# A change to a kernel

A Trainium2 kernel in raw Bass for eight cores. Each change is traced through the code before it is run; then its result is given, and at the end why.

## The inputs

From the reference program:

~~~python
D_MODEL = 1024
BATCH = 8
SEQ = 4096
DEPTH = 1
N_MEM = 256
GRID_W = 64
HEAD_DIM = 128
D_MIX = 2 * D_MODEL
A_WIDTH = D_MIX // 2
A_HEADS = A_WIDTH // HEAD_DIM
A_KV_HEADS = A_HEADS // 4
A_GROUP = A_HEADS // A_KV_HEADS
A_KV_WIDTH = A_KV_HEADS * HEAD_DIM
Q_BLOCK = 128
ROPE_AXIS_DIM = HEAD_DIM // 2
ROPE_THETA = 10000.0
B_WIDTH = D_MIX // 4
B_HEADS = B_WIDTH // HEAD_DIM
B_QKV_WIDTH = 3 * B_WIDTH
N_DIR = 2
CONV_K = 5
CHUNK = 64
M_WIDTH = D_MIX // 4
M_HEADS = M_WIDTH // HEAD_DIM
IN_WIDTHS = (A_WIDTH, A_KV_WIDTH, A_KV_WIDTH, B_QKV_WIDTH, N_DIR * B_HEADS, N_DIR * B_HEADS, M_WIDTH, D_MIX)
IN_WIDTH = A_WIDTH + 2 * A_KV_WIDTH + B_QKV_WIDTH + 2 * N_DIR * B_HEADS + M_WIDTH + D_MIX
EPS = 1e-6
def setup_inputs(seed: int = 0) -> dict:
    key = jax.random.key(seed)
    ks = jax.random.split(key, 16)
    f32 = jnp.float32
    nrm = lambda k, shp: jax.random.normal(k, shp, f32)
    dt = jnp.exp(jax.random.uniform(ks[8], (DEPTH, N_DIR, B_HEADS), f32, np.log(1e-3), np.log(1e-1)))
    return {
        "x": nrm(ks[0], (BATCH, SEQ, D_MODEL)),
        "mem": nrm(ks[1], (BATCH, N_MEM, D_MODEL)),
        "norm_pre_w": 1.0 + 0.02 * nrm(ks[2], (DEPTH, D_MODEL)),
        "w_in": nrm(ks[3], (DEPTH, D_MODEL, IN_WIDTH)) * D_MODEL ** -0.5,
        "q_norm_w": 1.0 + 0.02 * nrm(ks[4], (DEPTH, HEAD_DIM)),
        "k_norm_w": 1.0 + 0.02 * nrm(ks[5], (DEPTH, HEAD_DIM)),
        "conv_w": nrm(ks[6], (DEPTH, CONV_K, B_QKV_WIDTH)) * CONV_K ** -0.5,
        "a_log": jnp.log(jax.random.uniform(ks[7], (DEPTH, N_DIR, B_HEADS), f32, 1.0, 16.0)),
        "dt_bias": dt + jnp.log(-jnp.expm1(-dt)),
        "delta_norm_w": 1.0 + 0.02 * nrm(ks[9], (DEPTH, HEAD_DIM)),
        "mem_norm_w": 1.0 + 0.02 * nrm(ks[10], (DEPTH, D_MODEL)),
        "w_mem_kv": nrm(ks[11], (DEPTH, D_MODEL, 2 * M_WIDTH)) * D_MODEL ** -0.5,
        "w_out": nrm(ks[12], (DEPTH, D_MIX, D_MODEL)) * D_MIX ** -0.5,
        "norm_post_w": 1.0 + 0.02 * nrm(ks[13], (DEPTH, D_MODEL)),
    }
~~~

## The kernel

This version passes the check below. Parts that the changes do not touch are left out, as marked.

~~~python
import contextlib
import itertools
import math
import numpy as np
import concourse.bass as bass
import concourse.mybir as mybir
from concourse.bass_utils import run_bass_kernel_spmd
F32 = mybir.dt.float32
BF16 = mybir.dt.bfloat16
ALU = mybir.AluOpType
AF = mybir.ActivationFunctionType
AX = mybir.AxisListType
# ... lines 13 to 18 left out
def hs(h):
    return slice(h * 128, (h + 1) * 128)
def half(p):
    return slice(64 * p, 64 * p + 64)
def v4(a):
    return a.rearrange("p (h d) -> p h d", h=4)
class Ctx:
    def __init__(self, nc, top, SL):
        self.nc, self.top, self.SL = nc, top, SL
        self.NT, self.NB = SL // 128, SL // 512
        self.pe, self.act, self.dve, self.pool, self.sp = nc.tensor, nc.scalar, nc.vector, nc.gpsimd, nc.sync
        def din(name, shape, dt=F32):
            return nc.dram_tensor(name, shape, dt, kind="ExternalInput").ap()
        def dscr(name, shape, dt=BF16):
            return nc.dram_tensor(name, shape, dt, kind="Internal").ap()
# ... lines 34 to 46 left out
        self.rope_d = din("rope", [128, 2 * SL])
        self.cst_d = din("cst", [128, 7 * 128])
        self.msk_d = din("msk", [128, 5 * 64])
# ... lines 50 to 56 stand in the diff
        self.y_s = dscr("y_s", [SL, 1536])
        self.grow_s = dscr("grow_s", [2, 2, 2, self.NT, 256], F32)
        self.ps = top.enter_context(nc.psum_tensor("ps", [128, 8, 512], F32))
        self.cst = self.tile(top, "cst", [128, 7, 128], F32)
        self.msk = self.tile(top, "msk", [128, 5, 64], F32)
        self.identb = self.tile(top, "identb", [128, 128], BF16)
        self.onesb = self.tile(top, "onesb", [128, 128], BF16)
        self.bones = self.tile(top, "bones", [128, 128], BF16)
        self.cb = self.tile(top, "cb", [128, 4], F32)
        self.gates = self.tile(top, "gates", [128, self.NT, 16], F32)
        self.GC = self.tile(top, "GC", [128, 2, self.NT, 4, 1], F32)
        self.BETA = self.tile(top, "BETA", [128, 2, self.NT, 4, 1], F32)
        self.ETAIL = self.tile(top, "ETAIL", [128, 2, 2, self.NT, 4, 1], F32)
        self.EDC = self.tile(top, "EDC", [128, 2, 2, self.NT, 4, 1], F32)
    def tile(self, st, name, shape, dt):
        return st.enter_context(self.nc.sbuf_tensor("sb_" + name, shape, dt))
    def sem(self, name):
# ... lines 74 to 79 stand in the diff
    c.cst_done = cst_done
    sp.dma_start(out=c.cst[:], in_=c.cst_d.rearrange("p (a b) -> p a b", a=7)).then_inc(cst_in, 16)
    sp.dma_start(out=c.msk[:], in_=c.msk_d.rearrange("p (a b) -> p a b", a=5)).then_inc(cst_in, 16)
# ... lines 83 to 87 left out
    dve.tensor_copy(c.identb[:], c.cst[:, 0, :]).then_inc(cst_done, 1)
    dve.tensor_copy(c.onesb[:], c.cst[:, 1, :]).then_inc(cst_done, 1)
    dve.tensor_copy(c.bones[:], c.cst[:, 4, :]).then_inc(cst_done, 1)
    dve.wait_ge(cst_done, 3)
    c.nc.all_engine_barrier()
def stage_front(c, hT, wst, wbf):
    NT, NB, SL = c.NT, c.NB, c.SL
    pe, act, dve, pool, sp = c.pe, c.act, c.dve, c.pool, c.sp
    ps = c.ps
    with contextlib.ExitStack() as st:
        T = lambda name, shape, dt: c.tile(st, name, shape, dt)
        NX = 3
        xt = [T("xt%d" % i, [128, 1024], F32) for i in range(NX)]
# ... lines 101 to 103 left out
        npre = c.npre
        nw = T("nw", [128, 4], F32)
# ... lines 106 to 119 stand in the diff
        f_par, f_wq, f_wv, f_rope = S("f_par"), S("f_wq"), S("f_wv"), [S("f_rope0"), S("f_rope1")]
        f_mm, f_val, f_sum = S("f_mm"), S("f_val"), S("f_sum")
        f_sq, f_ln, f_rs, f_vc = S("f_sq"), S("f_ln"), S("f_rs"), S("f_vc")
        f_ra, f_uv, f_q = S("f_ra"), S("f_uv"), [S("f_q0"), S("f_q1")]
        q_out, v_out = [S("q_out0"), S("q_out1")], [S("v_out0"), S("v_out1")]
        g_mm, g_cp = c.g_mm, c.g_cp
        w_in_v = c.w_in.rearrange("(kc p) n -> p kc n", p=128)
        NU = 5 * NB
# ... lines 128 to 130 left out
        def sp_program():
            def load_x(t):
                if t >= NX:
                    sp.wait_ge(n_hb, t - NX + 1)
                sp.dma_start(out=xt[t % NX][:], in_=c.x[t * 128:(t + 1) * 128, :]).then_inc(x_in[t % NX], 16)
            def load_rope(tb):
                if tb >= 2:
                    sp.wait_ge(f_ra, 4 * 5 * (tb - 1))
                sp.dma_start(out=rope[tb % 2][:], in_=c.rope_d.rearrange("p (a t) -> p a t", a=2)[:, :, tb * 512:(tb + 1) * 512]
                             ).then_inc(f_rope[tb % 2], 16)
            def store_q(u):
                tb, pr = u // 5, u % 5
                for k in range(2):
                    sp.wait_ge(f_q[k], u + 1)
                for h in range(2):
                    dst = c.qT_s[pr // 2][:, (2 * (pr % 2) + h) * SL:(2 * (pr % 2) + h + 1) * SL] if pr < 4 else c.kT_s[h]
# ... lines 147 to 154 stand in the diff
            for t in range(NX, 6):
                load_x(t)
            for u in range(NU):
                tb, pr = u // 5, u % 5
                if pr == 1 and tb + 1 < NB:
                    load_rope(tb + 1)
# ... lines 161 to 165 left out
                if pr >= 1:
                    store_v(4 * tb + pr - 1)
            store_q(NU - 2)
            store_q(NU - 1)
            for i in range(2):
                sp.wait_ge(q_out[i], 32 * (NU // 2))
                sp.wait_ge(v_out[i], 16 * (NT // 2))
        def pool_program():
            pool.dma_start(out=npre[:, :, 0], in_=c.npre_d).then_inc(f_par, 16)
# ... lines 175 to 182 stand in the diff
                    pool.tensor_tensor(wq[:, :, 2 * pr + s, :].rearrange("p k (a m) -> p k a m", m=32), src,
                                       npre[:].unsqueeze(3).to_broadcast([128, 8, 4, 32]), ALU.mult).then_inc(f_wq, 1)
            pool.wait_ge(c.w_in_sem[0], 16)
# ... lines 186 to 191 stand in the diff
            cast(1, 3, 1, 256)
# ... lines 193 to 199 stand in the diff
                pool.dma_start(out=wst[i][:], in_=w_in_v[:, :, 1536 + 512 * i:2048 + 512 * i]).then_inc(c.w_in_sem[i], 16)
            def scale_v(u):
# ... lines 202 to 204 left out
                pool.tensor_tensor(qst[u % 2][:, 1], ra[u % 2][:, 1], rs[u % 2][:], ALU.mult).then_inc(f_q[1], 1)
            for u in range(NU):
                b = u % 2
                pool.wait_ge(f_ra, 4 * (u + 1))
                pool.tensor_tensor(ra[b][:, 0], ra[b][:, 0], ra[b][:, 2], ALU.subtract).then_inc(f_uv, 1)
                pool.tensor_tensor(ra[b][:, 1], ra[b][:, 1], ra[b][:, 3], ALU.add).then_inc(f_uv, 1)
# ... lines 211 to 213 left out
            pool.wait_ge(f_uv, 2 * NU)
            scale_v(NU - 1)
            for i in range(2):
                pool.wait_ge(c.w_in_sem[i], 32 + 16 * (1 - i))
                pool.tensor_tensor(wbf[i][:], wst[i][:], npre[:].to_broadcast([128, 8, 512]), ALU.mult).then_inc(c.w_bf, 1)
        def pe_program():
# ... lines 220 to 232 left out
            def values(t):
                if t == 0:
# ... lines 235 to 243 stand in the diff
                tb, pr = u // 5, u % 5
                if pr == 0:
                    pe.wait_ge(n_ev[0], 2 * (tb + 1))
                    pe.wait_ge(n_ev[1], 2 * (tb + 1))
                pe.wait_ge(f_wq, 2 * (pr + 1))
                for s in range(2):
                    if u >= 2:
                        pe.wait_ge(f_ra, 4 * (u - 2) + 2 * s + 2)
                    for kc in range(8):
                        i = pe.matmul(ps[:, bk(u, s), :], wq[:, kc, 2 * pr + s, :], hT[:, kc, tb * 512:(tb + 1) * 512],
                                      start=(kc == 0), stop=(kc == 7))
                    i.then_inc(f_mm, 1)
                if u >= 1:
# ... lines 257 to 275 stand in the diff
                act.activation(out=junk[:], in_=xt[t % NX][:], func=AF.Square, accum_out=ss[:, t, 0:1]).then_inc(n_ss, 1)
                act.wait_ge(n_ss, 3 * t + 1)
# ... lines 278 to 280 left out
            def evac(t):
                act.wait_ge(n_tr, t + 1)
                act.copy(*hTv(t)).then_inc(n_ev[0], 1)
            def root(u):
                act.wait_ge(f_sum, u + 1)
                if u >= 1:
# ... lines 287 to 296 stand in the diff
                    evac(t - 1)
            for t in range(4, 6):
                stats(t)
            for u in range(NU):
                tb, pr = u // 5, u % 5
# ... lines 302 to 307 left out
                    stats(tile_of(u) + 2)
                if u >= 1:
# ... lines 310 to 325 stand in the diff
                if t >= 2:
                    dve.wait_ge(n_tr, t - 1)
                dve.tensor_scalar(hb[t % 2][:], xt[t % NX][:], ss[:, t, 2:3], None, ALU.mult).then_inc(n_hb, 1)
# ... lines 329 to 331 left out
            def scale_u(u):
                dve.wait_ge(f_rs, u + 1)
                dve.wait_ge(f_uv, 2 * (u + 1))
# ... lines 335 to 347 stand in the diff
                wcol = nw[:, 0:2] if pr < 4 else nw[:, 2:4]
                if pr == 0:
                    dve.wait_ge(f_rope[tb % 2], 16 * (tb // 2 + 1))
# ... lines 351 to 353 left out
                for s in range(2):
                    dve.wait_ge(f_sq, 2 * u + s + 1)
                    for k in range(2):
                        dve.scalar_tensor_tensor(out=ra[b][:, (0, 3)[k] if s == 0 else (2, 1)[k]], in0=ps[:, bk(u, s), :],
                                                 scalar=wcol[:, s:s + 1], in1=rope[tb % 2][:, k if s == 0 else 1 - k],
                                                 op0=ALU.mult, op1=ALU.mult).then_inc(f_ra, 1)
# ... lines 360 to 373 left out
def stage_proj(c, hT, wst, wbf):
    NT, NB, SL = c.NT, c.NB, c.SL
    pe, act, dve, pool, sp = c.pe, c.act, c.dve, c.pool, c.sp
    ps = c.ps
    with contextlib.ExitStack() as st:
        T = lambda name, shape, dt: c.tile(st, name, shape, dt)
# ... lines 380 to 399 left out
        rec, pT, mq, yst = rsd[0], halves(rsd[1]) + halves(rsd[2]), halves(rsd[3]), halves(lnv[0])
        th = sl
        S = c.sem
# ... lines 403 to 406 left out
        npre, w_in_sem, w_bf, g_cp = c.npre, c.w_in_sem, c.w_bf, c.g_cp
# ... lines 408 to 422 left out
        w_in_v = c.w_in.rearrange("(kc p) n -> p kc n", p=128)
# ... lines 424 to 438 left out
        def pool_program():
# ... lines 440 to 459 left out
            for s in range(NBC):
                ct, tb = b_tile(s)
# ... lines 462 to 476 left out
        def sp_program():
            def store_m(b):
                sp.wait_ge(m_y, b + 1)
                sp.dma_start(out=c.mixT_s[b // NB][:, (b % NB) * 512:(b % NB + 1) * 512], in_=yst[b % 2][:]).then_inc(m_out[b % 2], 16)
            for t in range(2):
                sp.dma_start(out=mt[t][:], in_=c.mem[t * 128:(t + 1) * 128, :]).then_inc(m_t, 16)
            for s in range(NBC):
                ct, tb = b_tile(s)
# ... lines 485 to 488 left out
                sp.dma_start(out=c.bT_s[ct, :, tb * 512:(tb + 1) * 512], in_=fst[s % 4][:]).then_inc(f_out[s % 4], 16)
            for s in range(ZS):
                _, _, ct, tb = z_tile(s)
                sp.wait_ge(z_f, s + 1)
                sp.dma_start(out=c.szT_s[ct, :, tb * 512:(tb + 1) * 512], in_=fst[s % 4][:]).then_inc(f_out[s % 4], 16)
# ... lines 494 to 505 left out
        def gate_pe():
            pe.wait_ge(gt_g, 1)
            pe.wait_ge(c.cst_done, 2)
# ... lines 509 to 531 left out
        def gate_act_tail():
# ... lines 533 to 536 left out
            act.wait_ge(gt_cp, 2)
            for p in range(2):
# ... lines 539 to 545 stand in the diff
                    dve.tensor_copy(gab[half(p), :, ph], gv[half(p), :, ph ^ p]).then_inc(gt_ab, 1)
            dve.wait_ge(gt_ab, 4)
            dve.wait_ge(gt_in, 64)
            dve.tensor_tensor(gab[:, 0], gab[:, 0], dtbt[:].to_broadcast([128, 2, NT, 4]), ALU.add).then_inc(gt_ab, 1)
            dve.wait_ge(gt_A, 1)
            dve.tensor_scalar(nA[:], nA[:], -1.0, None, ALU.mult).then_inc(gt_A, 1)
            dve.wait_ge(gt_A, 2)
            dve.wait_ge(gt_u, 2)
            dve.tensor_tensor(Gt, gab[:, 0], nA[:].to_broadcast([128, 2, NT, 4]), ALU.mult).then_inc(gt_g, 1)
# ... lines 555 to 565 left out
        def pe_program():
            for s in range(NBC + 4):
# ... lines 568 to 574 left out
                if s < NBC:
                    ct, tb = b_tile(s)
# ... lines 577 to 586 left out
                if 0 <= v < NBC:
                    ct, tb = b_tile(v)
                    o = tb * 512
                    pe.wait_ge(b_pre, min(v + 2, (ct + 1) * NB))
# ... lines 591 to 620 left out
            for s in range(LZ):
# ... lines 622 to 624 left out
                if s < ZS:
                    g, cl, ct, tb = z_tile(s)
# ... lines 627 to 637 left out
                if b >= 0:
                    h, tb = b // NB, b % NB
# ... lines 640 to 728 left out
        def dve_program():
# ... lines 730 to 735 left out
            for s in range(NBC + 5):
# ... lines 737 to 740 left out
                if s < NBC:
                    ct, tb = b_tile(s)
# ... lines 743 to 751 left out
                if 0 <= m < NBC and b_tile(m)[0] < 8:
# ... lines 753 to 756 left out
                    dve.tensor_tensor(sl[f][:], ps[:, 2 + m % 4, :], rsd[f][:], ALU.mult).then_inc(b_sl, 1)
                e = s - 5
                if e >= 0 and b_tile(e)[0] < 8:
# ... lines 760 to 763 left out
                    dve.tensor_tensor(fst[f][:], sl[f][:], rsd[f][:], ALU.mult).then_inc(b_f, 1)
            gate_dve()
            for s in range(LZ):
                if s == GM + 2:
                    gate_dve_tail()
                if s < ZS:
                    dve.wait_ge(z_th, s + 1)
                    dve.wait_ge(f_out[s % 4], 16 * ((NBC + s) // 4))
                    dve.scalar_tensor_tensor(out=fst[s % 4][:], in0=th[s % 4][:], scalar=1.0, in1=ps[:, s % 3, :],
                                             op0=ALU.add, op1=ALU.mult).then_inc(z_f, 1)
                b = m_block(s, 2)
                if b >= 0:
# ... lines 776 to 780 left out
                    dve.tensor_tensor(yst[b % 2][:], ps[:, 6, :], rec[:], ALU.mult).then_inc(m_y, 1)
# ... lines 782 to 809 left out
def stage_main(c):
    NT, NB, SL = c.NT, c.NB, c.SL
    pe, act, dve, pool, sp = c.pe, c.act, c.dve, c.pool, c.sp
    ps, msk = c.ps, c.msk
    NCH, H = SL // 64, NT
    with contextlib.ExitStack() as st:
# ... lines 816 to 822 stand in the diff
        yq = [T("yq%d" % i, [128, 6, 128], BF16) for i in range(2)]
        BQ = [T("BQ%d" % i, [128, 12, 128], BF16) for i in range(3)]
# ... lines 825 to 843 left out
        ofst = T("ofst", [128, NT, 4, 128], BF16)
        osum = T("osum", [128, 4, 128], F32)
# ... lines 846 to 852 stand in the diff
        WS = max(1, SL // 64 // 32)
        S = c.sem
        a_kv, a_q, a_one = [S("a_kv0"), S("a_kv1")], [S("a_q0"), S("a_q1")], S("a_one")
        a_s, a_p, a_o, a_y = (S(n) for n in ("a_s", "a_p", "a_o", "a_y"))
        y_out = [S("y_out0"), S("y_out1")]
        d_bq, d_gr, d_eg = [S("d_bq%d" % i) for i in range(3)], [S("d_gr0"), S("d_gr1")], [S("d_eg0"), S("d_eg1")]
        d_y = [S("d_y0"), S("d_y1")]
# ... lines 860 to 875 left out
        acc = lambda j, a: ps[:, 3 + j, a * 129:a * 129 + 129]
# ... lines 877 to 894 left out
        def delta_sp():
            def load_bq(cc):
# ... lines 897 to 899 left out
                for p in range(2):
                    sp.dma_start(out=BQ[cc % 3][:, :, half(p)], in_=bcts[:, :, lo(cc)[p]]).then_inc(d_bq[cc % 3], 16)
            def load_gr(cc):
# ... lines 903 to 905 left out
                for p in range(2):
                    sp.dma_start(out=GR[cc % 2][half(p)].rearrange("p h i -> p (h i)"),
                                 in_=c.grow_s[0, ph, p, m:m + 1, :].to_broadcast([64, 256])).then_inc(d_gr[cc % 2], 16)
            def load_eg(cc):
# ... lines 910 to 912 left out
                for p in range(2):
                    sp.dma_start(out=EG[cc % 2][:, p].rearrange("d h i -> d (h i)"),
                                 in_=c.grow_s[1, ph, p, m:m + 1, :].to_broadcast([128, 256])).then_inc(d_eg[cc % 2], 16)
# ... lines 916 to 942 left out
        def delta_pe():
            def kt(cc):
# ... lines 945 to 1020 left out
            def z5(cc):
# ... lines 1022 to 1028 left out
                for p in range(2):
                    for h in range(4):
                        pe.matmul(Z[half(p), h], qg[cc % 2][:, h, half(p)], Sb[cc % 2][:, way(cc, p), h], start=(h == 0), stop=False)
                for h in range(4):
                    i = pe.matmul(Z[:, h], Ibd[cc % 3][:, h], vn[:, h], start=False, stop=(h == 3))
                i.then_inc(p_z5, 1)
            pe.wait_ge(a_one, 2)
            kt(0)
            yield
            kk(0)
            yield
            for s in range(NCH + 2):
# ... lines 1041 to 1069 left out
        def delta_dve():
            def kt(cc):
# ... lines 1072 to 1075 left out
            def kk(cc):
                dve.wait_ge(p_kk, cc + 1)
                dve.wait_ge(g_ea, cc + 1)
                dve.tensor_tensor(slots(W[0][:, :, 0]), byslot(ZQ[:, :, 1]), byslot(EA[cc % 2][:]), ALU.mult).then_inc(v_a0, 1)
                dve.wait_ge(e_i, cc + 1)
                for p in range(2):
                    dve.tensor_tensor(Ibd[cc % 3][half(p), :, half(p)], ZQ[half(p), :, 0], EI[cc % 2][half(p)], ALU.mult).then_inc(v_in, 1)
            def n0(s):
                dve.wait_ge(p_n0, s + 1)
                dve.tensor_copy(W[0][:, :, 2], XY[:, :, 2]).then_inc(v_n0, 1)
                dve.tensor_tensor(NI[0][:], XY[:, :, 2], eye, ALU.add).then_inc(v_n0, 1)
            def level(s, k):
                dve.wait_ge(p_l, 6 * s + k)
                if k <= 4:
                    dve.tensor_tensor(NI[k % 2][:], XY[:, :, 2], eye, ALU.add).then_inc(v_l, 1)
                    dve.tensor_copy(W[k % 2][:], XY[:, :, 0:3]).then_inc(v_l, 1)
                elif k == 5:
                    dve.tensor_tensor(NI[1][:], XY[:, :, 2], eye, ALU.add).then_inc(v_l, 1)
                    dve.tensor_copy(W[1][:, :, 1], XY[:, :, 1]).then_inc(v_l, 1)
                else:
                    for p in range(2):
                        dve.tensor_copy(byslot(Fbd[half(p), :, half(p)]), slots(XY[half(p), :, 1])).then_inc(v_f, 1)
# ... lines 1098 to 1214 left out
        def pool_program():
            def decay(cc):
# ... lines 1217 to 1223 left out
                pool.tensor_tensor(BS[:], msk[:, 2 + 2 * ph:3 + 2 * ph, :].to_broadcast([128, 4, 64]), col(c.BETA, cc, 64), ALU.mult).then_inc(g_bs, 1)
                pool.wait_ge(g_t, 2 * cc + 1)
                pool.tensor_tensor(tE[:], tE[:], msk[:, 1 + 2 * ph:2 + 2 * ph, :].to_broadcast([128, 4, 64]), ALU.add).then_inc(g_t, 1)
            def decay_a(cc):
# ... lines 1228 to 1231 left out
                pool.tensor_tensor(EA[cc % 2][:], EI[cc % 2][:], BS[:], ALU.mult).then_inc(g_ea, 1)
            def scaled(cc):
# ... lines 1234 to 1239 left out
                pool.tensor_tensor(v(kg[b][:]), v(BQ[cc % 3][:, 4:8]), eg, ALU.mult).then_inc(g_kq, 1)
                if cc >= 2:
                    pool.wait_ge(p_z5, cc - 1)
                pool.tensor_tensor(v(qg[b][:]), v(BQ[cc % 3][:, 0:4]), eg, ALU.mult).then_inc(g_kq, 1)
            def tail(cc):
# ... lines 1245 to 1247 left out
                for p in range(2):
                    pool.tensor_tensor(ktl[cc % 2][:, p], KV[cc % 2][:, 0:4], col(c.ETAIL[:, p], cc, 128), ALU.mult).then_inc(g_ktl, 1)
            def square(cc):
# ... lines 1251 to 1253 left out
                pool.tensor_tensor(osq[:], osum[:], osum[:], ALU.mult).then_inc(g_sq, 1)
            def load_wo(k):
                if k >= 1:
                    pool.wait_ge(w_cast, 4 * k)
                pool.dma_start(out=wos[:], in_=w_out_v[:, 4 * k:4 * k + 4, :]).then_inc(w_load, 16)
            def cast_wo(k):
                if k % 4 == 0:
                    pool.wait_ge(w_load, 16 * (k // 4 + 1 + 1))
                if 8 <= k < 12:
                    pool.tensor_tensor(c.wo[:, k, :], wos[:, k % 4, :], dwt[:, 0].to_broadcast([128, 1024]), ALU.mult).then_inc(w_cast, 1)
                else:
                    pool.tensor_copy(c.wo[:, k, :], wos[:, k % 4, :]).then_inc(w_cast, 1)
# ... lines 1266 to 1272 left out
            for s in range(NCH + 2):
                if s - 2 >= H:
                    square(s - 2)
                if s % WS == WS - 1 and s // WS < 16:
# ... lines 1277 to 1282 stand in the diff
                    scaled(s)
                    if s >= 1:
                        for p in range(2):
                            d = way(s, p)
                            pool.wait_ge(v_st, 2 * (s - 1) + way(s - 1, d) + 1)
                            pool.tensor_tensor(Sp[:, d], St[:, d], edc(s, p), ALU.mult).then_inc(g_sp, 1)
                if s + 2 < NCH:
                    decay_a(s + 2)
# ... lines 1291 to 1302 stand in the diff
                    sp.wait_ge(a_s, (b - 1) * HB)
                sp.dma_start(out=qt[b % 2][:, 0:w * 256], in_=c.qT_s[g][:, i0 * 128:(i0 + 2 * w) * 128]).then_inc(a_q[b % 2], 16)
            def store_q(b):
                sp.wait_ge(a_y, 4 * (b + 1))
                for head, t, n, k in stores[b]:
                    sp.dma_start(out=c.y_s[t * 128:(t + n) * 128, hs(head)].rearrange("(a t) d -> t a d", t=128),
                                 in_=yq[b % 2][:, k:k + n, :]).then_inc(y_out[b % 2], 16)
# ... lines 1310 to 1315 stand in the diff
                    store_q(b - 1)
                for k in range(phases(hh)):
                    next(delta, None)
            store_q(NBLK - 1)
            for _ in delta:
# ... lines 1321 to 1325 left out
        phases = lambda hh: counts[hh] - (counts[hh - 1] if hh > 0 else 0)
        pieces = lambda hh: upto[hh] - (upto[hh - 1] if hh > 0 else 0)
        def pe_program():
            def scores(hh):
# ... lines 1330 to 1341 stand in the diff
                scores(hh)
            for hh in range(NH):
                b, (kt, j) = hh // HB, order[hh % HB]
                g, _, w = blocks[b]
                pe.wait_ge(a_p, hh + 1)
                if hh + 3 < NH:
# ... lines 1348 to 1355 stand in the diff
                    next(delta, None)
            for _ in delta:
                pass
        def act_program():
            delta = delta_act()
            for hh in range(NH):
                act.wait_ge(a_s, hh + 1)
                w = blocks[hh // HB][2] * 128
                act.activation(out=pT[hh % NP][:, 0:w], in_=ps[:, hh % 3, 0:w], func=AF.Exp, scale=SCALE).then_inc(a_p, 1)
                if hh >= 2:
                    for k in range(phases(hh - 2)):
                        next(delta, None)
# ... lines 1368 to 1380 stand in the diff
                if b >= 2 and j == 0:
                    dve.wait_ge(y_out[b % 2], stored(b - 2))
                v = ps[:, 3 + j, 0:w * 129].rearrange("p (a e) -> p a e", a=w)
                t = slice(j * w, (j + 1) * w)
# ... lines 1385 to 1387 left out
                dve.tensor_tensor(yq[b % 2][:, t], v[:, :, 0:128], rec[b % 2][:, t].to_broadcast([128, w, 128]), ALU.mult).then_inc(a_y, 1)
# ... lines 1389 to 1401 left out
def stage_out(c):
    NT, NB, SL = c.NT, c.NB, c.SL
    pe, act, dve, pool, sp = c.pe, c.act, c.dve, c.pool, c.sp
    ps = c.ps
# ... lines 1406 to 1423 stand in the diff
        szv = c.szT_s.rearrange("c p t -> p c t")
        pin = lambda t: ps[:, (t % 2) * 2:(t % 2) * 2 + 2, :].rearrange("p a b -> p (a b)")
        ptr = lambda t, k: c.psb(4 + 2 * (t % 2) + k)
        def sp_program():
            def load_block(qb):
                if qb >= 2:
                    sp.wait_ge(o_mm, 4 * (qb - 1))
                    sp.wait_ge(o_mx, 8 * (qb - 1))
# ... lines 1432 to 1469 stand in the diff
                qb, sub = t // 4, t % 4
                if t + 1 < NT:
# ... lines 1472 to 1475 left out
                if t >= 2:
                    pe.wait_ge(o_y, t - 1)
# ... lines 1478 to 1491 left out
        def dve_program():
            def gate(t):
                qb, sub = t // 4, t % 4
                if sub == 0:
                    dve.wait_ge(o_m[qb % 2], 32 * (qb // 2 + 1))
                    dve.tensor_tensor(mm_t[qb % 2][:], mm_t[qb % 2][:], sz[qb % 2][:, 12:16, :], ALU.mult).then_inc(o_mz, 1)
                dve.wait_ge(o_tr, t + 1)
                if t >= 2:
                    dve.wait_ge(o_mm, t - 1)
                for k, (a0, a1) in enumerate(((0, 8), (8, 12))):
                    dve.tensor_tensor(mx[t % 2][:, a0:a1, :], ptr(t, k)[:, 0:(a1 - a0) * 128].rearrange("p (a i) -> p a i", a=a1 - a0),
                                      sz[qb % 2][:, a0:a1, hs(sub)], ALU.mult).then_inc(o_mx, 1)
            gate(0)
            dve.wait_ge(o_par, 16)
            for t in range(NT):
                if t + 1 < NT:
                    gate(t + 1)
                dve.wait_ge(o_rms, 3 * t + 3)
                if t >= 2:
# ... lines 1511 to 1516 stand in the diff
        act_program()
        dve_program()
        c.nc.all_engine_barrier()
def build_nc(SL=4096):
    nc = bass.Bass("TRN2", target_bir_lowering=False)
    with contextlib.ExitStack() as top:
        c = Ctx(nc, top, SL)
        stage_consts(c)
        with contextlib.ExitStack() as p12:
            hT = c.tile(p12, "hT", [128, 8, SL], BF16)
            c.npre = c.tile(p12, "npre", [128, 8, 1], F32)
            c.w_in_sem = [c.sem("w_in0"), c.sem("w_in1")]
            c.w_bf, c.g_mm, c.g_cp = c.sem("w_bf"), c.sem("g_mm"), c.sem("g_cp")
            wst = [c.tile(p12, "wst%d" % i, [128, 8, 512], F32) for i in range(2)]
            wbf = [c.tile(p12, "wbf%d" % i, [128, 8, 512], BF16) for i in range(2)]
# ... lines 1532 to 1537 stand in the diff
def host_consts(SL):
    t = np.arange(SL)
    inv = 10000.0 ** (-np.arange(0, 64, 2, dtype=np.float32) / 64.0)
# ... lines 1541 to 1544 left out
    rope = np.concatenate([np.tile(v.reshape(SL, 64).T, (2, 1)) for v in (cos, sin)], 1)
# ... lines 1546 to 1598 left out
def kernel(**inputs):
    SL = inputs["x"].shape[1]
# ... lines 1601 to 1605 left out
~~~

## The check

Each version is built for the chip and then run in the instruction-level simulator with its race detector on. The run must end, and the outputs must be finite and agree with the reference within bounds. A version can fail by a data race, a semaphore race, a deadlock, NaN or inf, wrong values, a read of memory that it has not written, or a refusal by the build. The simulator fills memory that was never written with NaN and refuses most reads of bytes that still belong to an earlier tile. The race detector takes semaphore waits and drains, with what follows from them, as order. Queue order serves between TensorE's matmuls and transposes, except in the row-tile case below; on another engine it does not order a compute instruction's write after an earlier compute instruction's read, whatever the distance. It also counts as data races, when nothing orders them, two engines on one PSUM bank and 32-partition quadrant, reads included; two matmuls from different row tiles of one tiling mode into one bank and quadrant; and two Pool instructions in which different Q7 cores both read or both write the same 16 partitions, the cores being counted from each operand's start partition. A wait on an engine's compute instruction covers its earlier compute instructions. Most reads of SBUF or PSUM bytes last written under another tensor's name are refused, padding included.

## Change 1, to the kernel above

~~~diff
--- before.py
+++ after.py
@@ -50,7 +50,7 @@
         self.out = nc.dram_tensor("out", [SL, 1024], F32, kind="ExternalOutput").ap()
         self.qT_s = dscr("qT_s", [2, 128, 4 * SL])
         self.kT_s = dscr("kT_s", [2, 128, SL])
-        self.v_s = dscr("v_s", [SL, 256])
+        self.v_s = dscr("v_s", [2, 128, self.NT, 130])
         self.bT_s = dscr("bT_s", [12, 128, SL])
         self.szT_s = dscr("szT_s", [16, 128, SL])
         self.mixT_s = dscr("mixT_s", [4, 128, SL])
@@ -74,6 +74,8 @@
         return self.top.enter_context(self.nc.semaphore(name))
     def psb(self, b):
         return self.ps[:, b, :].bitcast(BF16)
+def sz0(c):
+    return c.wos[:].rearrange("p a b -> p (a b)").bitcast(BF16).rearrange("p (a i) -> p a i", a=16)
 def stage_consts(c):
     dve, sp = c.dve, c.sp
     cst_in, cst_done = c.sem("cst_in"), c.sem("cst_done")
@@ -106,14 +108,14 @@
         wq = T("wq", [128, 8, 10, 128], BF16)
         wv = T("wv", [128, 8, 256], BF16)
         wg = T("wg", [128, 8, 16], BF16)
-        wgf = T("wgf", [128, 8, 16], F32)
         rope = [T("rope%d" % i, [128, 2, 512], F32) for i in range(2)]
         sq = [T("sq%d" % i, [128, 2, 512], BF16) for i in range(2)]
         rs = [T("rs%d" % i, [128, 512], F32) for i in range(2)]
+        wgf = rs[1][:, 0:128].rearrange("p (k n) -> p k n", k=8)
         ln = T("ln", [128, 512], F32)
         ra = [T("ra%d" % i, [128, 4, 512], F32) for i in range(2)]
         qst = [T("qst%d" % i, [128, 2, 512], BF16) for i in range(2)]
-        vst = [T("vst%d" % i, [128, 256], BF16) for i in range(2)]
+        vst = [T("vst%d" % i, [128, 2, 130], BF16) for i in range(2)]
         S = c.sem
         x_in = [S("x_in%d" % i) for i in range(NX)]
         n_ss, n_hb, n_tr, n_ev = S("n_ss"), S("n_hb"), S("n_tr"), [S("n_ev0"), S("n_ev1")]
@@ -147,8 +149,10 @@
                     sp.dma_start(out=dst[:, tb * 512:(tb + 1) * 512].rearrange("(s d) t -> d s t", s=2),
                                  in_=qst[u % 2][half(h)]).then_inc(q_out[u % 2], 16)
             def store_v(t):
+                if t == 0:
+                    sp.wait_ge(c.cst_done, 5)
                 sp.wait_ge(f_vc, t + 1)
-                sp.dma_start(out=c.v_s[t * 128:(t + 1) * 128, :], in_=vst[t % 2][:]).then_inc(v_out[t % 2], 16)
+                sp.dma_start(out=c.v_s[:, :, t, :].rearrange("g p e -> p g e"), in_=vst[t % 2][:]).then_inc(v_out[t % 2], 16)
             for t in range(NX):
                 load_x(t)
             load_rope(0)
@@ -175,8 +179,7 @@
             pool.dma_start(out=nw[:], in_=c.qkw_d).then_inc(f_par, 16)
             pool.dma_start(out=wst[0][:], in_=w_in_v[:, :, 0:512]).then_inc(c.w_in_sem[0], 16)
             pool.dma_start(out=wst[1][:], in_=w_in_v[:, :, 512:1024]).then_inc(c.w_in_sem[1], 16)
-            pool.dma_start(out=wgf[:], in_=w_in_v[:, :, 3072:3088]).then_inc(f_par, 16)
-            pool.wait_ge(f_par, 48)
+            pool.wait_ge(f_par, 32)
             def cast(k, pr, b, c0):
                 for s in range(2):
                     src = wst[b][:, :, c0:c0 + 256].rearrange("p k (a s m) -> p k a s m", s=2, m=32)[:, :, :, s, :]
@@ -186,6 +189,7 @@
             cast(0, 0, 0, 0)
             cast(0, 1, 0, 256)
             pool.wait_ge(f_wq, 4)
+            pool.dma_start(out=wgf, in_=w_in_v[:, :, 3072:3088]).then_inc(f_par, 16)
             pool.dma_start(out=wst[0][:], in_=w_in_v[:, :, 1024:1536]).then_inc(c.w_in_sem[0], 16)
             pool.wait_ge(c.w_in_sem[1], 16)
             cast(1, 2, 1, 0)
@@ -193,7 +197,8 @@
             pool.wait_ge(c.w_in_sem[0], 32)
             cast(2, 4, 0, 0)
             pool.tensor_tensor(wv[:], wst[0][:, :, 256:512], npre[:].to_broadcast([128, 8, 256]), ALU.mult).then_inc(f_wv, 1)
-            pool.tensor_tensor(wg[:], wgf[:], npre[:].to_broadcast([128, 8, 16]), ALU.mult).then_inc(f_wv, 1)
+            pool.wait_ge(f_par, 48)
+            pool.tensor_tensor(wg[:], wgf, npre[:].to_broadcast([128, 8, 16]), ALU.mult).then_inc(f_wv, 1)
             pool.wait_ge(f_wq, 10)
             pool.wait_ge(f_wv, 1)
             for i in range(2):
@@ -235,9 +240,20 @@
                     pe.wait_ge(f_wv, 1)
                 else:
                     pe.wait_ge(f_vc, t)
+                    pe.wait_ge(g_cp, (t - 1) // 4)
                 for kc in range(8):
                     i = pe.matmul(ps[:, 7, 0:256], hT[:, kc, t * 128:(t + 1) * 128], wv[:, kc, :], start=(kc == 0), stop=(kc == 7))
                 i.then_inc(f_val, 1)
+            def gate(tb):
+                pe.wait_ge(f_wv, 2)
+                pe.wait_ge(f_vc, 4 * (tb + 1))
+                q = 2 * tb // NB
+                for k in range(8):
+                    ck = 8 * tb + k
+                    o = 256 + 16 * (k if q == 0 else 7 - k)
+                    for kc in range(8):
+                        i = pe.matmul(ps[half(q), 7, o:o + 16], hT[:, kc, ck * 64:ck * 64 + 64], wg[:, kc, :], start=(kc == 0), stop=(kc == 7))
+                i.then_inc(g_mm, 1)
             for t in range(4):
                 turn(t)
             for u in range(NU):
@@ -257,19 +273,12 @@
                     sums(u - 1)
                 if tile_of(u) < NT:
                     turn(tile_of(u))
+                if pr == 0 and tb >= 1:
+                    gate(tb - 1)
                 if pr >= 1:
                     values(4 * tb + pr - 1)
             sums(NU - 1)
-            pe.wait_ge(f_wv, 2)
-            for t in range(NT):
-                if t >= 4:
-                    pe.wait_ge(g_cp, t - 3)
-                else:
-                    pe.wait_ge(f_ra, 4 * NU)
-                for q, tk in enumerate((slice(t * 64, t * 64 + 64), slice(SL - 64 - t * 64, SL - t * 64))):
-                    for kc in range(8):
-                        i = pe.matmul(ps[half(q), t % 4, 0:16], hT[:, kc, tk], wg[:, kc, :], start=(kc == 0), stop=(kc == 7))
-                i.then_inc(g_mm, 1)
+            gate(NB - 1)
         def act_program():
             def stats(t):
                 act.wait_ge(x_in[t % NX], 16 * (t // NX + 1))
@@ -287,10 +296,17 @@
                     act.wait_ge(f_rs, u)
                 act.activation(out=ln[:], in_=ps[:, 4 + u % 2, :], func=AF.Ln, scale=1.0 / 128, bias=c.cb[:, 0:1]).then_inc(f_ln, 1)
                 act.wait_ge(f_ln, u + 1)
+                if u == 1:
+                    act.wait_ge(f_wv, 2)
                 if u >= 2:
                     act.wait_ge(f_q[0], u - 1)
                     act.wait_ge(f_q[1], u - 1)
                 act.activation(out=rs[u % 2][:], in_=ln[:], func=AF.Exp, scale=-0.5).then_inc(f_rs, 1)
+            def gate(tb):
+                q = 2 * tb // NB
+                t0 = 8 * tb if q == 0 else SL // 64 - 8 - 8 * tb
+                act.wait_ge(g_mm, tb + 1)
+                act.copy(c.gates[half(q), t0:t0 + 8, :], ps[half(q), 7, 256:384].rearrange("p (t n) -> p t n", t=8)).then_inc(g_cp, 1)
             for t in range(4):
                 stats(t)
                 if t >= 1 and (t - 1) % 2 == 0:
@@ -310,16 +326,16 @@
                     root(u - 1)
                 if tile_of(u) < NT and tile_of(u) % 2 == 0:
                     evac(tile_of(u))
+                if pr == 0 and tb >= 1:
+                    gate(tb - 1)
                 if pr >= 1:
                     t = 4 * tb + pr - 1
                     act.wait_ge(f_val, t + 1)
                     if t >= 2:
                         act.wait_ge(v_out[t % 2], 16 * (t // 2))
-                    act.copy(vst[t % 2][:], ps[:, 7, 0:256]).then_inc(f_vc, 1)
+                    act.copy(vst[t % 2][:, :, 0:128], ps[:, 7, 0:256].rearrange("p (g d) -> p g d", g=2)).then_inc(f_vc, 1)
             root(NU - 1)
-            for t in range(NT):
-                act.wait_ge(g_mm, t + 1)
-                act.copy(c.gates[:, t, :], ps[:, t % 4, 0:16]).then_inc(g_cp, 1)
+            gate(NB - 1)
         def dve_program():
             def normal(t):
                 dve.wait_ge(n_ss, 3 * t + 3)
@@ -335,13 +351,15 @@
                 if u >= 2:
                     dve.wait_ge(q_out[u % 2], 32 * (u // 2))
                 dve.tensor_tensor(qst[u % 2][:, 0], ra[u % 2][:, 0], rs[u % 2][:], ALU.mult).then_inc(f_q[0], 1)
+            for i in range(2):
+                dve.memset(vst[i][:, :, 128:130], 1.0).then_inc(c.cst_done, 1)
             for t in range(4):
                 normal(t)
                 if t >= 1 and (t - 1) % 2 == 1:
                     evac(t - 1)
             evac(3)
             normal(4)
-            dve.wait_ge(f_par, 48)
+            dve.wait_ge(f_par, 32)
             for u in range(NU):
                 tb, pr = u // 5, u % 5
                 b = u % 2
@@ -539,7 +557,7 @@
                 act.activation(out=c.ETAIL[half(p), p, :, :, :, 0], in_=tmpg[half(p)], func=AF.Exp).then_inc(gt_ev, 1)
         def gate_dve():
             dve.memset(c.ETAIL[:], 0.0)
-            dve.wait_ge(g_cp, NT)
+            dve.wait_ge(g_cp, NB)
             gv = c.gates[:].rearrange("p m (k d h) -> p k d m h", k=2, d=2)
             for p in range(2):
                 for ph in range(2):
@@ -816,7 +834,7 @@
         T = lambda name, shape, dt: c.tile(st, name, shape, dt)
         NP = 6
         kT = T("kT", [128, 2, SL], BF16)
-        vp = T("vp", [128, NT, 2, 130], BF16)
+        vp = T("vp", [128, 2, NT, 130], BF16)
         qt = [T("qt%d" % i, [128, 768], BF16) for i in range(2)]
         pT = [T("pT%d" % i, [128, 384], BF16) for i in range(NP)]
         rec = [T("rec%d" % i, [128, 6, 1], F32) for i in range(2)]
@@ -846,7 +864,7 @@
         osq = T("osq", [128, 4, 128], F32)
         sso = T("sso", [128, 3, 4, 1], F32)
         yb = [T("yb%d" % i, [128, 4, 128], BF16) for i in range(2)]
-        wos = T("wos", [128, 4, 1024], F32)
+        wos = c.wos
         dwt = T("dwt", [128, 1, 1], F32)
         w_load, w_cast = c.sem("w_load"), c.sem("w_cast")
         w_out_v = c.w_out.rearrange("(kc p) n -> p kc n", p=128)
@@ -1277,6 +1295,10 @@
                     cast_wo(s // WS)
                     if s // WS % 4 == 3 and s // WS < 15:
                         load_wo(s // WS // 4 + 1)
+                    if s // WS == 15:
+                        pool.wait_ge(w_cast, 16)
+                        pool.dma_start(out=sz0(c), in_=c.szT_s.rearrange("c p t -> p c t")[:, :, 0:512]).then_inc(c.o_m[0], 16)
+                        pool.dma_start(out=c.mm0[:], in_=c.mixT_s.rearrange("c p t -> p c t")[:, :, 0:512]).then_inc(c.o_m[0], 16)
                 if s + 2 < NCH:
                     decay(s + 2)
                 if s < NCH:
@@ -1291,12 +1313,13 @@
                 if s + 1 < NCH:
                     tail(s + 1)
         def sp_program():
-            for g in range(2):
-                sp.dma_start(out=kT[:, g], in_=c.kT_s[g]).then_inc(a_kv[g], 16)
-                if g == 0:
-                    sp.dma_start(out=qt[0][:], in_=c.qT_s[0][:, 0:768]).then_inc(a_q[0], 16)
-                sp.dma_start(out=vp[:, :, g, 0:128], in_=c.v_s[:, hs(g)].rearrange("(t p) d -> p t d", p=128)).then_inc(a_kv[g], 16)
+            def load_vp(g):
+                sp.dma_start(out=vp[:, g], in_=c.v_s[g]).then_inc(a_kv[g], 16)
+            sp.dma_start(out=qt[0][:], in_=c.qT_s[0][:, 0:768]).then_inc(a_q[0], 16)
+            sp.dma_start(out=kT[:, 0], in_=c.kT_s[0]).then_inc(a_q[0], 16)
             delta = delta_sp()
+            next(delta)
+            load_vp(0)
             def load_q(b):
                 g, i0, w = blocks[b]
                 if b >= 2:
@@ -1310,6 +1333,9 @@
             load_q(1)
             for hh in range(NH):
                 b, r = hh // HB, hh % HB
+                if hh == 8:
+                    sp.dma_start(out=kT[:, 1], in_=c.kT_s[1]).then_inc(a_kv[1], 16)
+                    load_vp(1)
                 if r == 2 and 1 <= b < NBLK - 1:
                     load_q(b + 1)
                 if r == 6 and b >= 1:
@@ -1330,12 +1356,11 @@
                 b, (n, j) = hh // HB, order[hh % HB]
                 g, _, w = blocks[b]
                 if hh % HB == 0:
-                    pe.wait_ge(a_q[b % 2], 16 * (b // 2 + 1))
+                    pe.wait_ge(a_q[b % 2], 16 * (b // 2 + 2 - b % 2))
                 if hh == NH // 2:
                     pe.wait_ge(a_kv[1], 32)
                 pe.matmul(ps[:, hh % 3, 0:w * 128], kT[:, g, n * 128:(n + 1) * 128], qt[b % 2][:, j * w * 128:(j + 1) * w * 128],
                           start=True, stop=True).then_inc(a_s, 1)
-            pe.wait_ge(a_kv[0], 32)
             pe.wait_ge(a_one, 1)
             delta = delta_pe()
             for hh in range(3):
@@ -1348,8 +1373,10 @@
                     scores(hh + 3)
                 if kt == 0 and b > 0:
                     pe.wait_ge(a_y, 4 * (b - 1) + 2 * j + 2)
+                if hh == 0:
+                    pe.wait_ge(a_kv[0], 16)
                 for a in range(w):
-                    i = pe.matmul(acc(j, a), pT[hh % NP][:, hs(a)], vp[:, kt, g, 0:129], start=(kt == 0 and a == 0),
+                    i = pe.matmul(acc(j, a), pT[hh % NP][:, hs(a)], vp[:, g, kt, 0:129], start=(kt == 0 and a == 0),
                                   stop=(kt == NT - 1 and a == w - 1))
                 i.then_inc(a_o, 1)
                 for k in range(pieces(hh)):
@@ -1368,13 +1395,12 @@
             for _ in delta:
                 pass
         def dve_program():
-            dve.memset(vp[:, :, :, 128:130], 1.0).then_inc(a_one, 1)
             dve.memset(Sp[:], 0.0)
             dve.memset(Sb[0][:], 0.0)
             for i in range(3):
                 dve.memset(Ibd[i][:], 0.0)
             dve.memset(Fbd[:], 0.0).then_inc(a_one, 1)
-            dve.wait_ge(a_one, 2)
+            dve.wait_ge(a_one, 1)
             delta = delta_dve()
             def normalise(b, j):
                 w = blocks[b][2]
@@ -1406,18 +1432,19 @@
     with contextlib.ExitStack() as st:
         T = lambda name, shape, dt: c.tile(st, name, shape, dt)
         wo = c.wo
+        NY, NX = 6, 4
         npost = T("npost", [128, 1024], F32)
-        ym = [T("ym%d" % i, [128, 12, 128], BF16) for i in range(3)]
-        mm_t = [T("mm%d" % i, [128, 4, 512], BF16) for i in range(2)]
-        sz = [T("sz%d" % i, [128, 16, 512], BF16) for i in range(2)]
+        ym = [T("ym%d" % i, [128, 12, 128], BF16) for i in range(NY)]
+        mm_t = [c.mm0, T("mm1", [128, 4, 512], BF16)]
+        sz = [sz0(c), T("sz1", [128, 16, 512], BF16)]
         mx = [T("mx%d" % i, [128, 12, 128], BF16) for i in range(2)]
-        xt = [T("xt6%d" % i, [128, 1024], F32) for i in range(2)]
+        xt = [T("xt6%d" % i, [128, 1024], F32) for i in range(NX)]
         yt = [T("yt%d" % i, [128, 1024], F32) for i in range(2)]
         junk = T("junk6", [128, 1024], BF16)
         ss = T("st6", [128, NT, 4], F32)
         S = c.sem
         o_par = S("o_par")
-        o_yin, o_m, o_x = [S("o_yin%d" % i) for i in range(3)], [S("o_m0"), S("o_m1")], [S("o_x0"), S("o_x1")]
+        o_yin, o_m, o_x = [S("o_yin%d" % i) for i in range(NY)], c.o_m, [S("o_x%d" % i) for i in range(NX)]
         o_tr, o_mx, o_mz, o_mm, o_rms, o_y, o_r = (S(n) for n in ("o_tr", "o_mx", "o_mz", "o_mm", "o_rms", "o_y", "o_r"))
         o_st = [S("o_st0"), S("o_st1")]
         mixv = c.mixT_s.rearrange("c p t -> p c t")
@@ -1432,38 +1459,42 @@
                 sp.dma_start(out=sz[qb % 2][:], in_=szv[:, :, qb * 512:(qb + 1) * 512]).then_inc(o_m[qb % 2], 16)
                 sp.dma_start(out=mm_t[qb % 2][:], in_=mixv[:, :, qb * 512:(qb + 1) * 512]).then_inc(o_m[qb % 2], 16)
             def load_y(t):
-                if t >= 3:
-                    sp.wait_ge(o_tr, t - 2)
-                sp.dma_start(out=ym[t % 3][:].rearrange("p h d -> p (h d)"), in_=c.y_s[t * 128:(t + 1) * 128, :]).then_inc(o_yin[t % 3], 16)
-            load_y(0)
-            load_block(0)
-            load_y(1)
+                if t >= NY:
+                    sp.wait_ge(o_tr, t - NY + 1)
+                sp.dma_start(out=ym[t % NY][:].rearrange("p h d -> p (h d)"), in_=c.y_s[t * 128:(t + 1) * 128, :]).then_inc(o_yin[t % NY], 16)
+            def load_x(t):
+                if t >= NX:
+                    sp.wait_ge(o_r, t - NX + 1)
+                sp.dma_start(out=xt[t % NX][:], in_=c.x[t * 128:(t + 1) * 128, :]).then_inc(o_x[t % NX], 16)
+            for t in range(4):
+                load_y(t)
+            load_x(0)
             load_block(1)
+            for t in range(4, NY):
+                load_y(t)
+            for t in range(1, NX):
+                load_x(t)
             for t in range(NT):
-                if t + 2 < NT:
-                    load_y(t + 2)
-                if t >= 2:
-                    sp.wait_ge(o_r, t - 1)
-                sp.dma_start(out=xt[t % 2][:], in_=c.x[t * 128:(t + 1) * 128, :]).then_inc(o_x[t % 2], 16)
+                if t + NY < NT:
+                    load_y(t + NY)
                 if t % 4 == 3 and t // 4 + 2 < NB:
                     load_block(t // 4 + 2)
+                if t + NX < NT:
+                    load_x(t + NX)
         def pool_program():
             pool.dma_start(out=npost[:], in_=c.npost_d).then_inc(o_par, 16)
             for t in range(NT):
-                pool.wait_ge(o_y, t + 1)
-                pool.wait_ge(o_x[t % 2], 16 * (t // 2 + 1))
-                pool.tensor_tensor(yt[t % 2][:], yt[t % 2][:], xt[t % 2][:], ALU.add).then_inc(o_r, 1)
                 pool.wait_ge(o_r, t + 1)
                 pool.dma_start(out=c.out[t * 128:(t + 1) * 128, :], in_=yt[t % 2][:]).then_inc(o_st[t % 2], 16)
             for i in range(2):
                 pool.wait_ge(o_st[i], 16 * (NT // 2))
         def pe_program():
             def turn(t):
-                pe.wait_ge(o_yin[t % 3], 16 * (t // 3 + 1))
+                pe.wait_ge(o_yin[t % NY], 16 * (t // NY + 1))
                 if t >= 2:
                     pe.wait_ge(o_mx, 2 * (t - 1))
                 for a in range(12):
-                    i = pe.transpose(ptr(t, a // 8)[:, hs(a % 8)], ym[t % 3][:, a, :], c.identb[:])
+                    i = pe.transpose(ptr(t, a // 8)[:, hs(a % 8)], ym[t % NY][:, a, :], c.identb[:])
                 i.then_inc(o_tr, 1)
             turn(0)
             for t in range(NT):
@@ -1511,6 +1542,9 @@
                     dve.wait_ge(o_st[t % 2], 16 * (t // 2))
                 dve.scalar_tensor_tensor(out=yt[t % 2][:], in0=pin(t), scalar=ss[:, t, 2:3], in1=npost[:],
                                          op0=ALU.mult, op1=ALU.mult).then_inc(o_y, 1)
+                dve.wait_ge(o_y, t + 1)
+                dve.wait_ge(o_x[t % NX], 16 * (t // NX + 1))
+                dve.tensor_tensor(yt[t % 2][:], yt[t % 2][:], xt[t % NX][:], ALU.add).then_inc(o_r, 1)
         sp_program()
         pool_program()
         pe_program()
@@ -1532,6 +1566,9 @@
             stage_front(c, hT, wst, wbf)
             stage_proj(c, hT, wst, wbf)
         c.wo = c.tile(top, "wo", [128, 16, 1024], BF16)
+        c.wos = c.tile(top, "wos", [128, 4, 1024], F32)
+        c.mm0 = c.tile(top, "mm0", [128, 4, 512], BF16)
+        c.o_m = [c.sem("o_m0"), c.sem("o_m1")]
         stage_main(c)
         stage_out(c)
     return nc
~~~

### Trace

1. The diff in order.
   - `v_s` becomes [2,128,NT,130].
   - `sz0` views `wos` (16 KiB per partition) as bf16 [128,16,512].
   - Front: `wgf` becomes a view of `rs[1]`, and `vst` gains ones columns. `store_v` waits `cst_done` 5, and the `wgf` DMA moves later with `f_par` waits of 32 and 48.
   - Front PE and ACT: gate matmuls move into the loop, in bank 7 columns 256:384. `g_mm` and `g_cp` now count to NB.
   - Front DVE: two memsets are added. Proj: `g_cp` wait is NB.
   - Main: `vp` layout, shared `wos`, prefetch into `sz0` and `mm0`, `a_q`/`a_kv` counts, load order. One `a_one` increment is removed.
   - Out: six `ym`, four `xt`; the residual add moves to DVE.
   - Build: `wos`, `mm0` and `o_m` are allocated at top.

2. V layout. `store_v(t)` writes `c.v_s[:, :, t, :]`, viewed [128,2,130], from `vst[t%2]` [128,2,130]. `load_vp(g)` reads [128,NT,130], so key t*128+p sits at partition p, slot t. The PV matmul uses `vp[:, g, kt, 0:129]`, with column 128 equal to one. Who writes the ones? The DVE memsets take `cst_done` from 3 to 5, and SP waits for 5 at t=0. ACT writes only columns 0:128 afterwards, so the columns stay valid. This closes.

3. `wgf` inside `rs[1]`. Could `root(1)` overwrite it? ACT waits `f_wv` 2 at u=1, and the second `f_wv` increment is on the instruction that reads `wgf`. Pool waits `f_par` 48 before that read. Is the DVE wait of 32 ambiguous? Pool passes 32 before it issues the third DMA, so only the first two can meet it. Pool's casts need no ACT result, so no cycle appears. This closes.

4. Gate indices, NT=32, NB=8. At tb=0, q=0, chunk k goes to column 256+16k and `gates` t=k. At tb=4, q=1, chunk 32+k goes to slot 7-k with t0=64-8-32=24, so t=31-k. At tb=7, t0=0 and t=7-k. This equals the old mapping of chunk 63-t in the upper half. Eight groups of 16 columns run one after another, each complete before the next start. As the Trainium skill's page on PSUM states, `first_mm` clears bits and not data, so earlier finished columns survive.

5. Bank 7 between PE and ACT. PE order around the first gate:
   - u=4 (tb=0, pr=4): `values(3)`.
   - u=5 (tb=1, pr=0): `gate(0)`, after `pe.wait_ge(f_vc, 4)`, ending with g_mm=1.
   - u=6 (tb=1, pr=1): `values(4)`, after `pe.wait_ge(f_vc, 4)` and `pe.wait_ge(g_cp, (4 - 1) // 4)`, which is g_cp ≥ 0.

   ACT at u=5 runs `root(4)`, a possible `evac`, then `gate(0)`: wait g_mm 1, copy `ps[half(0), 7, 256:384]`, g_cp=1. Does anything hold `values(4)` until that copy ends? `f_vc` 4 comes from the vst copy of tile 3, at ACT u=4, before the gate copy. `g_cp` 0 is no wait at all. `values(5)` waits g_cp 1, one call late.

6. Could another wait on PE at u=6 cover the copy? The main matmuls wait `f_ra` 4*4+2 and 4*4+4=20, the DVE products of u=4, which need `f_sq` up to 10. `sums(5)` concerns the squares of u=5; those lines are left out, but they stand ahead of `stats` and `root` in ACT's iteration 5, hence ahead of the gate copy. The transpose turn at u=6 can depend on evacuations; ACT's iteration-5 `evac` is printed before `gate(tb - 1)`. The bodies of `turn` and `sums` are left out. What is printed shows no ACT instruction after the gate copy whose completion PE needs at u=6.

7. The pattern repeats. Middle trip tb=4: `gate(3)` produces g_cp=4 and `values(16)` waits 15//4=3. Last, tb=7: `gate(6)` produces g_cp=7 and `values(28)` waits 27//4=6. Columns 0:256 and 256:384 differ, but the bank is 7 and partitions 0:64 (64:128 later) are common. The skill's PSUM page states that a different address in the same bank and quadrant still collides, and that guarding must be by bank and quadrant. This is an unordered PE write against an ACT read.

8. Opposite direction: `gate(tb)` waits `f_vc` 4(tb+1), so the vst copies are finished before PE writes the gates. At the tail, `gate(7)` waits 32. This closes.

9. Proj waits `g_cp` NB=8, and eight gate calls give eight. This closes.

10. Main loads. `a_q[0]` gets 32 for block 0 (`qt[0]` and `kT[:, 0]`), and the wait is 16*(0+2-0)=32. Block 1 waits 16, block 2 waits 48. `a_kv[0]` 16 covers `vp[:, 0]`, and `a_kv[1]` 32 covers `kT[:, 1]` plus `vp[:, 1]`. The counts agree. The first phase body of `delta_sp` is left out.

11. `a_one`. The `vp` memset carried one increment and is removed; the Fbd memset's increment remains, so the printed total is 1. The DVE wait becomes 1 and `pe_program` waits 1. But `delta_pe` still holds `pe.wait_ge(a_one, 2)` before `kt(0)`, and no hunk touches it. No printed line gives the second increment. PE therefore stops at the first `next(delta, None)` in stage_main, and ACT, DVE and SP follow. This is a hang, met much later than step 5: stage_front ends and stage_proj runs before it.

12. `sz0` prefetch. Pool waits `w_cast` 16, all casts read, then loads `szT_s` block 0 into the same tensor `wos` and mixT block 0 into `mm0`. `o_m[0]` reaches 32, as `gate(0)` in stage_out wants. `load_block(2)` waits `o_mm` 4 and `o_mx` 8. This closes.

13. Stage out. DVE adds into `yt` after `o_y` t+1 and `o_x[t%4]`. SP reloads `xt` after `o_r` t-3, and Pool stores after `o_r`. PE reuses `pin` after `o_y`, which covers the DVE read. `ym` with six slots waits `o_tr` t-5. These close.

14. Weighing. Two faults stand. The bank 7 conflict between `values(4)` and the ACT gate copy is in stage_front; the missing order does not depend on timing, and it recurs in seven blocks. The `a_one` hang comes two stages later. A race detector active during the run meets the first in the seventh unit of stage_front. If races were reported only at the end of a completed run, the hang would be seen instead. The forecast is a data race on PSUM bank 7.

Verdict before the run: it fails with a data race (chance of passing: 3 in 100).

### Result

The version failed with a data race.

~~~text
PsumBankConflict: PSUM bank conflict (core 0): PE WRITE(ps) and the earlier Activation READ(ps) both use PSUM bank 7, partitions 0-31, and nothing orders them: the earlier instruction is Activation instruction #65 and engine PE is only synchronized with Activation instructions through #64.
Prior Instruction I-2925 : ACT TensorCopy out=[dt.float32@sb_gates_set:[[512, 64], [1, 128]]] in=[dt.float32@ps_set+3840:[[4096, 64], [1, 128]]]  update:S[g_cp]++1
Current Instruction I-1040 :  PE Matmult out=[dt.float32@ps_set+3584:[[4096, 128], [1, 256]]] in=[dt.bfloat16@sb_wv_set:[[2048, 128], [1, 256]], dt.bfloat16@sb_hT_set+512:[[32768, 128], [1, 128]]] start_tensor_calc=True stop_tensor_calc=False tile_size=(128, 128) tile_position=(0, 0) 
~~~

## Trying a fix

Steps 5 to 7 found this: `values(4)` writes bank 7 (I-1040), while `gate(0)`'s copy, Activation #65 (I-2925), lies beyond the ordered #64. `values(t)` must wait for `t // 4` copies. Step 11's stale `a_one` count in `delta_pe` needs one.

~~~diff
--- before.py
+++ after.py
@@ -241,5 +241,5 @@
                 else:
                     pe.wait_ge(f_vc, t)
-                    pe.wait_ge(g_cp, (t - 1) // 4)
+                    pe.wait_ge(g_cp, t // 4)
                 for kc in range(8):
                     i = pe.matmul(ps[:, 7, 0:256], hT[:, kc, t * 128:(t + 1) * 128], wv[:, kc, :], start=(kc == 0), stop=(kc == 7))
@@ -1051,5 +1051,5 @@
                     i = pe.matmul(Z[:, h], Ibd[cc % 3][:, h], vn[:, h], start=False, stop=(h == 3))
                 i.then_inc(p_z5, 1)
-            pe.wait_ge(a_one, 2)
+            pe.wait_ge(a_one, 1)
             kt(0)
             yield
~~~

`values(4)` now waits `g_cp` 1, and `values(28)` waits 7. ACT needs only `sums`, turns and products issued before each gate, so no cycle appears. `a_one` reaches one on the `Fbd` memset, which covers DVE's earlier memsets. Left-out lines remain the risk: the handover of bank 7 from the last gate copy to stage_proj, the early `next(delta)` on SP, and the SBUF total. A pass is more likely than not. Chance of passing: 77 in 100.

The patched version stopped with an error in the simulator.

~~~text
RuntimeError: Attempt to update semaphore #181 o_m0 but it's being used by a software dma
~~~

### A second try, on top of the first

The first try's faults no longer show; the run now reports another that they hid. Change 1's Pool prefetch adds 32 to `c.o_m[0]` from two software DMAs. In stage_out, SP's `load_block(2)` then puts its own two increments on `o_m[qb % 2]`, the same semaphore, #181 `o_m0`. The simulator refuses an update from elsewhere, here from SP's DMA, of a semaphore that a software DMA uses; SP's is likely the refused one, since the message names no instruction. Of `o_m`, step 12 checked only the count. The prefetch needs a semaphore raised by Pool DMAs alone. `o_par` is one, so it moves to the build and adds no semaphore: 32 plus `npost`'s 16 make 48, the only count that covers all three. SP's blocks on `o_m` are then 1, 2, 3 onward, so block qb needs 32 * ((qb + 1) // 2).

~~~diff
--- before.py
+++ after.py
@@ -1298,6 +1298,6 @@
                     if s // WS == 15:
                         pool.wait_ge(w_cast, 16)
-                        pool.dma_start(out=sz0(c), in_=c.szT_s.rearrange("c p t -> p c t")[:, :, 0:512]).then_inc(c.o_m[0], 16)
-                        pool.dma_start(out=c.mm0[:], in_=c.mixT_s.rearrange("c p t -> p c t")[:, :, 0:512]).then_inc(c.o_m[0], 16)
+                        pool.dma_start(out=sz0(c), in_=c.szT_s.rearrange("c p t -> p c t")[:, :, 0:512]).then_inc(c.o_par, 16)
+                        pool.dma_start(out=c.mm0[:], in_=c.mixT_s.rearrange("c p t -> p c t")[:, :, 0:512]).then_inc(c.o_par, 16)
                 if s + 2 < NCH:
                     decay(s + 2)
@@ -1444,5 +1444,5 @@
         ss = T("st6", [128, NT, 4], F32)
         S = c.sem
-        o_par = S("o_par")
+        o_par = c.o_par
         o_yin, o_m, o_x = [S("o_yin%d" % i) for i in range(NY)], c.o_m, [S("o_x%d" % i) for i in range(NX)]
         o_tr, o_mx, o_mz, o_mm, o_rms, o_y, o_r = (S(n) for n in ("o_tr", "o_mx", "o_mz", "o_mm", "o_rms", "o_y", "o_r"))
@@ -1525,5 +1525,8 @@
                 qb, sub = t // 4, t % 4
                 if sub == 0:
-                    dve.wait_ge(o_m[qb % 2], 32 * (qb // 2 + 1))
+                    if qb == 0:
+                        dve.wait_ge(o_par, 48)
+                    else:
+                        dve.wait_ge(o_m[qb % 2], 32 * ((qb + 1) // 2))
                     dve.tensor_tensor(mm_t[qb % 2][:], mm_t[qb % 2][:], sz[qb % 2][:, 12:16, :], ALU.mult).then_inc(o_mz, 1)
                 dve.wait_ge(o_tr, t + 1)
@@ -1534,5 +1537,5 @@
                                       sz[qb % 2][:, a0:a1, hs(sub)], ALU.mult).then_inc(o_mx, 1)
             gate(0)
-            dve.wait_ge(o_par, 16)
+            dve.wait_ge(o_par, 48)
             for t in range(NT):
                 if t + 1 < NT:
@@ -1570,4 +1573,5 @@
         c.mm0 = c.tile(top, "mm0", [128, 4, 512], BF16)
         c.o_m = [c.sem("o_m0"), c.sem("o_m1")]
+        c.o_par = c.sem("o_par")
         stage_main(c)
         stage_out(c)
~~~

`o_m` is now raised by SP alone and `o_par` by Pool alone. Blocks 1 and 2 wait 32, blocks 3 and 4 wait 64, block 7 waits 128, which matches SP's loads. `npost` is issued without waiting for DVE, so 48 is always reached. The rewrite of `sz0` by `load_block(2)` still follows `o_mx` 8. The risk is a left-out wait on `o_m` or `o_par`, or a late fault in stage_out. The run likely reached that stage, so a pass is favoured. Chance of passing: 85 in 100.

The patched version passed the check.

The pass confirms the three mends together: `t // 4` orders the bank 7 copy, and `o_m` and `o_par` each have one kind of DMA raising them. The patched version was not run on a chip. The prefetch stays; what it gives up is that `gate(0)` in stage_out now waits for `npost` as well. The `a_one` edit was not tested alone, and that no left-out line raises it remains a guess.

## Why change 1 failed

The deciding rule, in the Trainium skill's page on PSUM, is one bank and quadrant, whatever the columns. Before the change the gate matmuls used banks 0 to 3 after the value loop, so no gate copy met a `values` write. That page measured disjoint columns too: `PSUM_COLLISION`, status 1004 and mostly wrong reads. If the two overlap in time, a chip would raise that error too (not run).

The second fault follows a rule of the simulator: a semaphore in use by a software DMA takes no update from elsewhere. Before the change the loads that raised `o_m` were issued by SP, in stage_out. The prefetch made Pool, whose DMAs are software DMAs, a second source.

The trace in hindsight. Step 5 decided the first failure and step 7 supplied the bank rule. Step 6 placed the squares of u=5 by left-out lines; the message settles that doubt, since PE is synchronized through the instruction directly before the copy.

Step 12's counts hold: 32 does arrive on `o_m[0]` for block 0. Its "This closes" does not: it tested the total and the overwrite, but not which kind of DMA raises the semaphore. The first try's run stopped there.

Step 11's hang was never seen, since the bank conflict came first and the first try already lowered the wait to `pe.wait_ge(a_one, 1)`. One `a_one` increment is printed against the old wait of 2, and two passed before the change removed the `vp` memset. The patched version runs to its end with the wait at 1.

To carry over. When a new tenant moves into spare columns of a PSUM bank, test the first access by another engine, read or write, after each of the tenant's accesses. A wait count with an off-by-one division can leave exactly that access free in each block while the block's later ones are held. When a load moves to another engine's queue, check who else raises its semaphore as well as the total.
